# A change to a kernel

A Trainium2 kernel in Tile for eight cores. Each change is traced through the code before it is run; then its result is given, and at the end why.

## The inputs

From the reference program:

~~~python
D_MODEL = 2048
BATCH = 1
SEQ = 512
DEPTH = 2
N_MIXERS = 2
N_SSD_LAYERS = (DEPTH + 1) // 2
N_SB_LAYERS = DEPTH // 2
PLE_DIM = 256
SSD_EXPAND = 2
SSD_D_INNER = SSD_EXPAND * D_MODEL
SSD_HEAD_DIM = 64
SSD_N_HEADS = SSD_D_INNER // SSD_HEAD_DIM
SSD_N_GROUPS = 8
SSD_HEADS_PER_GROUP = SSD_N_HEADS // SSD_N_GROUPS
SSD_D_STATE = 128
SSD_D_CONV = 4
SSD_CHUNK = 128
SSD_CONV_DIM = SSD_D_INNER + 2 * SSD_N_GROUPS * SSD_D_STATE
SSD_IN_DIM = SSD_D_INNER + SSD_CONV_DIM + SSD_N_HEADS
SB_HEAD_DIM = 128
SB_N_HEADS = D_MODEL // SB_HEAD_DIM
SB_WIDTH = SB_N_HEADS * SB_HEAD_DIM
SB_QBLOCK = 128
NORM_EPS = 1e-6
GATED_NORM_EPS = 1e-5
kernel_name = "ssd_stickbreaking_interleaved_ple"
_drawn_inputs = setup_float32
def setup_float32(seed: int = 0) -> dict:
    key = jax.random.key(0)
    ks = jax.random.split(key, 24)
    f32 = jnp.float32
    nrm = lambda k, shape, sc: jax.random.normal(k, shape, f32) * sc
    dt0 = jnp.exp(jax.random.uniform(ks[7], (N_SSD_LAYERS, SSD_N_HEADS), f32)
                  * (math.log(0.1) - math.log(0.001)) + math.log(0.001))
    return {
        "x": nrm(ks[0], (BATCH, SEQ, D_MODEL), 1.0),
        "p": nrm(ks[1], (DEPTH, BATCH, SEQ, PLE_DIM), 1.0),
        "norm_w": 1.0 + nrm(ks[2], (DEPTH, D_MODEL), 0.02),
        "ssd_in_w": nrm(ks[3], (N_SSD_LAYERS, D_MODEL, SSD_IN_DIM), D_MODEL ** -0.5),
        "ssd_conv_w": nrm(ks[4], (N_SSD_LAYERS, SSD_D_CONV, SSD_CONV_DIM), SSD_D_CONV ** -0.5),
        "ssd_conv_b": nrm(ks[5], (N_SSD_LAYERS, SSD_CONV_DIM), 0.02),
        "ssd_dt_bias": dt0 + jnp.log(-jnp.expm1(-dt0)),
        "ssd_a_log": jnp.log(jax.random.uniform(ks[8], (N_SSD_LAYERS, SSD_N_HEADS), f32, 1.0, 16.0)),
        "ssd_d": 1.0 + nrm(ks[9], (N_SSD_LAYERS, SSD_N_HEADS), 0.02),
        "ssd_gnorm_w": 1.0 + nrm(ks[10], (N_SSD_LAYERS, SSD_D_INNER), 0.02),
        "ssd_out_w": nrm(ks[11], (N_SSD_LAYERS, SSD_D_INNER, D_MODEL), SSD_D_INNER ** -0.5),
        "sb_in_w": nrm(ks[12], (N_SB_LAYERS, D_MODEL, 4 * SB_WIDTH), D_MODEL ** -0.5),
        "sb_qn_w": 1.0 + nrm(ks[13], (N_SB_LAYERS, SB_HEAD_DIM), 0.02),
        "sb_kn_w": 1.0 + nrm(ks[14], (N_SB_LAYERS, SB_HEAD_DIM), 0.02),
        "sb_out_w": nrm(ks[15], (N_SB_LAYERS, SB_WIDTH, D_MODEL), SB_WIDTH ** -0.5),
        "ple_norm_w": 1.0 + nrm(ks[16], (DEPTH, D_MODEL), 0.02),
        "ple_gate_w": nrm(ks[17], (DEPTH, D_MODEL, D_MODEL), D_MODEL ** -0.5),
        "ple_proj_w": nrm(ks[18], (DEPTH, PLE_DIM, D_MODEL), 0.5 * PLE_DIM ** -0.5),
    }
def setup_float32(seed=0):
    import zlib
    import numpy as np
    out = dict(_drawn_inputs(seed))
    spreads = {}
    factors = {'ssd_conv_b': 2.789,
     'ssd_d': 5.352,
     'ssd_gnorm_w': 4.082,
     'sb_qn_w': 8.0,
     'sb_kn_w': 8.0,
     'ple_norm_w': 8.0}
    for name, (base, spread) in spreads.items():
        noise = np.random.default_rng([zlib.crc32(name.encode()), seed]).standard_normal(out[name].shape)
        drawn = base * np.exp(spread * noise) if base else spread * noise
        out[name] = __import__('jax').numpy.asarray(drawn.astype(out[name].dtype))
    for name, factor in factors.items():
        out[name] = (out[name] * factor).astype(out[name].dtype)
    return out
def setup_inputs():
    return {k: jnp.asarray(v).astype(jnp.bfloat16) for k, v in setup_float32(0).items()}
~~~

## The kernel

This version passes the check below.

~~~python
from concourse import bass, mybir
from concourse.masks import make_identity
BF = mybir.dt.bfloat16
F32 = mybir.dt.float32
ACT = mybir.ActivationFunctionType
ALU = mybir.AluOpType
GROUPS = [list(range(8))]
NCH = 4
L = 128
D = 2048
KT = 16
EPS = 1e-6
GEPS = 1e-5
def input_shard_spec():
    ax = ("core_a", "core_b", "hbm")
    return {
        "x": (None, None, ax),
        "norm_w": (None, ax),
        "ssd_dt_bias": (None, ax),
        "ssd_a_log": (None, ax),
        "ssd_d": (None, ax),
        "ssd_gnorm_w": (None, ax),
        "ssd_out_w": (None, None, ax),
        "sb_out_w": (None, None, ax),
        "ple_norm_w": (None, ax),
        "ple_gate_w": (None, None, ax),
        "ple_proj_w": (None, None, ax),
    }
def bc_in(ap, n):
    p, m = ap.shape
    return ap.unsqueeze(2).to_broadcast([p, m, n])
def bc_mid(ap, n):
    p, m = ap.shape
    return ap.unsqueeze(1).to_broadcast([p, n, m])
def kernel(tc, ins, outs):
    nc = tc.nc
    ins = {k: v[tuple(slice(None) for _ in v.shape)] for k, v in ins.items()}
    V, S, P, T, SP = nc.vector, nc.scalar, nc.gpsimd, nc.tensor, nc.sync
    pid_sp = nc.sync.partition_id()
    pid_ac = nc.scalar.partition_id()
    x = ins["x"][0]
    in_w = ins["ssd_in_w"][0]
    sb_w = ins["sb_in_w"][0]
    out = outs[0][0]
    P0_cm = tc.tile_pool(name="keep", bufs=1)
    P0 = P0_cm.__enter__()
    work_cm = tc.tile_pool(name="work", bufs=2)
    work = work_cm.__enter__()
    ps_mm_cm = tc.tile_pool(name="psmm", bufs=4, space=bass.MemoryType.PSUM)
    ps_mm = ps_mm_cm.__enter__()
    ps_tp_cm = tc.tile_pool(name="pstp", bufs=2, space=bass.MemoryType.PSUM)
    ps_tp = ps_tp_cm.__enter__()
    ps_sm_cm = tc.tile_pool(name="pssm", bufs=2, space=bass.MemoryType.PSUM)
    ps_sm = ps_sm_cm.__enter__()
    def mm(shape):
        return ps_mm.tile(shape, F32, name="mm", tag="mm")
    def tpp(shape):
        return ps_tp.tile(shape, BF, name="tp", tag="tp")
    def smp(shape):
        return ps_sm.tile(shape, F32, name="sm", tag="sm")
    def f520(nm):
        return work.tile([128, 520], F32, name=nm, tag="f520", bufs=5)
    def b512(nm):
        return work.tile([128, 512], BF, name=nm, tag="b512", bufs=8)
    def f256(nm):
        return work.tile([128, 256], F32, name=nm, tag="f256", bufs=4)
    def b256(nm):
        return work.tile([128, 256], BF, name=nm, tag="b256", bufs=5)
    def heads(ap):
        return ap.rearrange("p (h d) -> p h d", h=8)
    ygat = [P0.tile([128, 8, 4, L], BF, name=f"ygat{c}") for c in range(NCH)]
    agp = [P0.tile([128, 2, 8, 129], F32, name=f"agp{i}") for i in range(2)]
    agat = [agp[c // 2][:, c % 2] for c in range(NCH)]
    bgat = [P0.tile([128, 8, 129], F32, name=f"bgat{c}")[:] for c in range(NCH)]
    ogat = [ygat[c][:, :, 0:2, :] for c in range(NCH)]
    W_out = P0.tile([128, 32, 256], BF, name="W_out")
    W_pr = P0.tile([128, 4, 256], BF, name="W_pr")
    W_g0 = P0.tile([128, KT, 256], BF, name="W_g0")
    W_x = P0.tile([128, KT, 512], BF, name="W_x")
    W_bc = P0.tile([128, 2, KT, 128], BF, name="W_bc")
    W_z = P0.tile([128, KT, 512], BF, name="W_z")
    W_dt = P0.tile([128, KT, 8], BF, name="W_dt")
    W_vg = W_x
    W_qk = [P0.tile([128, 8, 512], BF, name="W_qk0")[:], W_bc[:].rearrange("p a k c -> p (a k c)").rearrange("p (k c) -> p k c", c=512)]
    wz = W_z[:].rearrange("p k c -> p (k c)").rearrange("p (a k c) -> p a k c", a=2, c=256)
    W_so, W_g1 = wz[:, 0], wz[:, 1]
    h = P0.tile([128, NCH, 256], F32, name="h")
    p_sb = h[:].bitcast(BF).rearrange("p c (l f) -> p (c l) f", l=2)
    xs = P0.tile([128, NCH, 256], BF, name="xs")
    pph = P0.tile([128, 2 * NCH, 256], BF, name="pph")
    ident = P0.tile([128, 128], BF, name="ident")
    one_bf = P0.tile([1, 128], BF, name="one_bf")
    qk_w = P0.tile([128, 1], F32, name="qk_w")
    U_bf = P0.tile([128, 128], BF, name="U_bf")
    SL_bf = P0.tile([128, 128], BF, name="SL_bf")
    mats = P0.tile([128, 3, 128], F32, name="mats")
    nhalf = P0.tile([128, 8], F32, name="nhalf")
    halfc = P0.tile([128, 1], F32, name="halfc")
    cols = P0.tile([128, 64], F32, name="cols")
    rows24 = P0.tile([128, 24], F32, name="rows24")
    diagD = P0.tile([128, 4, 128], BF, name="diagD")
    rb = P0.tile([128, 512], F32, name="rb")
    xpre = P0.tile([128, 6, 259], BF, name="xpre")
    dec = [P0.tile([128, 8, 128], BF, name=f"dec{c}") for c in range(NCH)]
    stf = P0.tile([128, 512], F32, name="stf")
    stage = P0.tile([40, 128], BF, name="stage")
    nstage = P0.tile([4, 128], BF, name="nstage")
    srow = P0.tile([1, 24], BF, name="srow")
    dt = P0.tile([128, NCH * 8], F32, name="dt")
    adt = P0.tile([128, NCH * 8], F32, name="adt")
    ex = P0.tile([128, 3, NCH * 8], F32, name="ex")
    dv = P0.tile([128, 4, NCH * 8], F32, name="dv")
    ea = P0.tile([128, 8], F32, name="ea")
    kT = P0.tile([128, 2, 512], BF, name="kT")
    vv = P0.tile([128, NCH, 256], BF, name="vv")
    order_cm = tc.manual_schedule()
    order_cm.__enter__()
    sbv = sb_w.rearrange("(k p) (j c) -> p k j c", p=128, j=4)
    cw, cb = ins["ssd_conv_w"][0], ins["ssd_conv_b"]
    NW0, NW1, PN, GN, CW, CB, QN = 0, 2, 4, 8, 12, 36, 42
    def row(c0, n):
        return stage[c0 - 4:c0 - 4 + n, :]
    def load_x(q):
        return SP.dma_start(
            out=W_x[:, :, q * 256:(q + 1) * 256],
            in_=in_w[:, bass.ds(pid_sp * 512 + 4096 + q * 256, 256)].rearrange("(k p) c -> p k c", p=128),
        )
    SP.dma_start(out=xs[:], in_=x.rearrange("(c p) f -> p c f", p=128))
    S.dma_start(out=nstage[:], in_=ins["norm_w"].rearrange("l (k p) -> (l k) p", p=128))
    P.dma_start(out=srow[:, 0:8], in_=ins["ssd_dt_bias"])
    P.dma_start(out=srow[:, 8:16], in_=ins["ssd_a_log"])
    P.dma_start(out=srow[:, 16:24], in_=ins["ssd_d"])
    SP.dma_start(out=row(PN, 4), in_=ins["ple_norm_w"].rearrange("l (k p) -> (l k) p", p=128))
    SP.dma_start(out=row(GN, 4), in_=ins["ssd_gnorm_w"][0].rearrange("(k p) -> k p", p=128))
    for t in range(4):
        S.dma_start(out=row(CW + 4 * t, 4), in_=cw[t, bass.ds(pid_ac * 512, 512)].rearrange("(k p) -> k p", p=128))
    S.dma_start(out=row(CW + 16, 4), in_=cw[:, bass.ds(pid_ac * 128 + 4096, 128)])
    S.dma_start(out=row(CW + 20, 4), in_=cw[:, bass.ds(pid_ac * 128 + 5120, 128)])
    SP.dma_start(out=row(QN, 1), in_=ins["sb_qn_w"])
    SP.dma_start(out=row(QN + 1, 1), in_=ins["sb_kn_w"])
    SP.dma_start(out=row(CB, 4), in_=cb[0, bass.ds(pid_sp * 512, 512)].rearrange("(k p) -> k p", p=128))
    SP.dma_start(out=row(CB + 4, 1), in_=cb[:, bass.ds(pid_sp * 128 + 4096, 128)])
    SP.dma_start(out=row(CB + 5, 1), in_=cb[:, bass.ds(pid_sp * 128 + 5120, 128)])
    load_x(0)
    def load_rest(after):
        d = SP.dma_start(out=W_dt[:], in_=in_w[:, bass.ds(pid_sp * 8 + 10240, 8)].rearrange("(k p) c -> p k c", p=128))
        tc.add_manual_dep(d.ins, after.ins.name, mybir.DependencyInfo(mybir.DependencyClass.Sync, mybir.DependencyReason.DATA), reason="the gathers go first")
        load_x(1)
        for i in range(2):
            SP.dma_start(out=W_bc[:, i], in_=in_w[:, bass.ds(pid_sp * 128 + 8192 + 1024 * i, 128)].rearrange("(k p) c -> p k c", p=128))
        for q in range(2):
            SP.dma_start(
                out=W_z[:, q * 8:(q + 1) * 8, :],
                in_=in_w[q * 1024:(q + 1) * 1024, bass.ds(pid_sp * 512, 512)].rearrange("(k p) c -> p k c", p=128),
            )
        for q in range(4):
            SP.dma_start(
                out=W_out[:, q * 8:(q + 1) * 8, :],
                in_=ins["ssd_out_w"][0, q * 1024:(q + 1) * 1024, :].rearrange("(k p) c -> p k c", p=128),
            )
        SP.dma_start(out=W_pr[:], in_=ins["ple_proj_w"].rearrange("l (k p) c -> p (l k) c", p=128))
        SP.dma_start(out=p_sb, in_=ins["p"].rearrange("l b (c q) f -> q (l b c) f", q=128))
        for q in range(2):
            SP.dma_start(out=W_g0[:, q * 8:(q + 1) * 8, :], in_=ins["ple_gate_w"][0, q * 1024:(q + 1) * 1024, :].rearrange("(k p) c -> p k c", p=128))
        for j in range(2):
            SP.dma_start(out=W_qk[0][:, :, j * 256:(j + 1) * 256], in_=sbv[:, 0:8, j, bass.ds(pid_sp * 256, 256)])
    def load_vg():
        for j in range(2):
            SP.dma_start(out=W_vg[:, :, j * 256:(j + 1) * 256], in_=sbv[:, :, 2 + j, bass.ds(pid_sp * 256, 256)])
    def load_k():
        for j in range(2):
            SP.dma_start(out=W_qk[1][:, :, j * 256:(j + 1) * 256], in_=sbv[:, 8:16, j, bass.ds(pid_sp * 256, 256)])
    def load_tail():
        for q in range(2):
            SP.dma_start(out=W_so[:, q * 8:(q + 1) * 8, :], in_=ins["sb_out_w"][0, q * 1024:(q + 1) * 1024, :].rearrange("(k p) c -> p k c", p=128))
        for q in range(2):
            SP.dma_start(out=W_g1[:, q * 8:(q + 1) * 8, :], in_=ins["ple_gate_w"][1, q * 1024:(q + 1) * 1024, :].rearrange("(k p) c -> p k c", p=128))
    make_identity(nc, ident[:])
    V.memset(nhalf[:], -0.5)
    V.memset(halfc[:], 0.5)
    V.memset(mats[:], 1.0)
    V.memset(one_bf[:], 1.0)
    P.affine_select(out=mats[:, 0, :], in_=mats[:, 0, :], pattern=[[1, 128]], compare_op=ALU.is_ge, fill=0.0, base=0, channel_multiplier=-1)
    P.affine_select(out=mats[:, 1, :], in_=mats[:, 1, :], pattern=[[-1, 128]], compare_op=ALU.is_gt, fill=0.0, base=0, channel_multiplier=1)
    tps = tpp([128, 4])
    T.transpose(tps[:], nstage[:], ident[0:4, 0:4])
    V.tensor_copy(cols[:, 0:4], tps[:])
    def tapcol(t, j):
        i = CW + (4 * t + j if j < 4 else 16 + 4 * (j - 4) + t)
        return cols[:, i:i + 1]
    cc_cm = tc.collective(
        replica_groups=GROUPS,
        shared_outs=[t[:] for t in (*ygat, *agp)] + bgat,
        sems=7 * NCH,
    )
    cc = cc_cm.__enter__()
    sems = iter(cc.sems)
    def bcast(dst, src, pat):
        sem = next(sems)
        inc = cc.remote_dma_broadcast_einops(dst, src, remote_sem=sem, repeat=pat)
        cc.wait_inc(sem, inc, acquire=[dst])
    def rstd_of(dst, src, n, scale, eps):
        m = work.tile([128, 8], F32, name="rst", tag="rst", bufs=4)
        V.tensor_scalar(m[:, 0:n], src, scale, eps, op0=ALU.mult, op1=ALU.add)
        P.tensor_tensor(out=dst, in0=m[:, 0:n], in1=nhalf[:, 0:n], op=ALU.pow)
    def send_pay(src, sq, wcol):
        pay = work.tile([128, 129], F32, name="pay", tag="pay", bufs=4)
        junk = b256("junk")
        pt = tpp([128, 2, 128])
        for j in range(2):
            T.transpose(pt[:, j, :], src[:, j * 128:(j + 1) * 128], ident[:])
        S.activation(junk[:], sq, ACT.Square, accum_out=pay[:, 128:129])
        last = V.tensor_tensor(pay[:, 0:128].bitcast(BF).rearrange("p (j t) -> p j t", j=2), pt[:], bc_in(cols[:, wcol:wcol + 2], 128), op=ALU.mult)
        return pay, last
    def send(src, sq, wcol, gat):
        pay, last = send_pay(src, sq, wcol)
        bcast(gat, pay[:], "R p f -> S p R f")
        return last
    def recv_rstd(c, gat, scale, eps, nm):
        ssum = work.tile([128, 1], F32, name="ssum", tag="ssum")
        V.tensor_reduce(ssum[:], gat[c][:, :, 128:129].rearrange("p r o -> p (r o)"), axis=mybir.AxisListType.X, op=ALU.add)
        r = work.tile([128, 1], F32, name=nm, tag=nm, bufs=4)
        rstd_of(r[:], ssum[:], 1, scale, eps)
        return r
    def hview(gat, c, kk):
        return gat[c][:, kk // 2, (kk % 2) * 64:(kk % 2) * 64 + 64].bitcast(BF)
    for c in range(NCH):
        last = send(xs[:, c, :], xs[:, c, :], NW0, agat[c])
    load_rest(last)
    V.tensor_copy(U_bf[:], mats[:, 0, :])
    V.tensor_copy(SL_bf[:], mats[:, 1, :])
    V.memset(xpre[:, :, 0:3], 0.0)
    tps = tpp([128, 40])
    T.transpose(tps[:], stage[:], ident[0:40, 0:40])
    V.tensor_copy(cols[:, 4:44], tps[:])
    V.tensor_scalar(qk_w[:], cols[:, QN:QN + 1], cols[:, QN + 1:QN + 2], 128.0 ** -0.5, op0=ALU.mult, op1=ALU.mult)
    rps = smp([128, 24])
    T.matmul(rps[:], lhsT=one_bf[:], rhs=srow[:], start=True, stop=True)
    V.tensor_copy(rows24[:], rps[:])
    for j in range(4):
        P.tensor_tensor(out=diagD[:, j, :].rearrange("p (a d) -> p a d", a=2), in0=ident[:].rearrange("p (a d) -> p a d", a=2), in1=bc_in(rows24[:, 16 + 2 * j:18 + 2 * j], 64), op=ALU.mult)
    rx = []
    def norm_rows(c):
        r = recv_rstd(c, agat, 1.0 / D, EPS, "rx")
        rx.append(r)
        dg = work.tile([128, 129], F32, name="dg", tag="pay", bufs=4)
        V.tensor_scalar(dg[:, 0:128], ident[:], r[:], None, op0=ALU.mult)
        ps = smp([128, 128])
        T.matmul(ps[:], lhsT=mats[:, 2, :], rhs=dg[:, 0:128], start=True, stop=True)
        S.activation(rb[:, c * L:(c + 1) * L], ps[:], ACT.Copy)
    def decays():
        dtp = smp([128, NCH, 8])
        for c in range(NCH):
            for k in range(KT):
                T.matmul(dtp[:, c, :], lhsT=hview(agat, c, k), rhs=W_dt[:, k, :], start=(k == 0), stop=(k == KT - 1))
            V.scalar_tensor_tensor(dv[:, 0, c * 8:(c + 1) * 8], dtp[:, c, :], rx[c][:], rows24[:, 0:8], op0=ALU.mult, op1=ALU.add)
        S.activation(dv[:, 1, :], dv[:, 0, :], ACT.Abs)
        S.activation(dv[:, 2, :], dv[:, 1, :], ACT.Exp, scale=-1.0)
        S.activation(dv[:, 3, :], dv[:, 2, :], ACT.Ln, bias=1.0)
        S.activation(ea[:], rows24[:, 8:16], ACT.Exp)
        V.scalar_tensor_tensor(dt[:], dv[:, 0, :], 0.0, dv[:, 3, :], op0=ALU.max, op1=ALU.add)
        V.scalar_tensor_tensor(adt[:].rearrange("p (c h) -> p c h", c=NCH), dt[:].rearrange("p (c h) -> p c h", c=NCH), -1.0, bc_mid(ea[:], NCH), op0=ALU.mult, op1=ALU.mult)
    def decay_cols():
        exs = smp([128, 3, NCH * 8])
        for i in range(3):
            T.matmul(exs[:, i, :], lhsT=mats[:, i, :], rhs=adt[:], start=True, stop=True)
        S.activation(ex[:], exs[:], ACT.Exp)
    def decay_mat(c):
        rh = f520("rh")[:].bitcast(BF)[:, 0:1024]
        rh3 = heads(rh)
        (V if c % 2 else P).tensor_tensor(out=rh3, in0=bc_mid(U_bf[:], 8), in1=bc_in(adt[:, c * 8:(c + 1) * 8], 128), op=ALU.mult)
        for q in range(2):
            sg = smp([128, 4, 128])
            T.matmul(sg[:], lhsT=SL_bf[:], rhs=rh3[:, q * 4:(q + 1) * 4, :], start=True, stop=True)
            S.activation(dec[c][:, q * 4:(q + 1) * 4, :], sg[:], ACT.Exp)
    xbc = {}
    zs = {}
    accs = {}
    def xproj(hf, j):
        t0 = hf * 256
        if hf not in xbc:
            xbc[hf] = work.tile([128, 6, 256], BF, name="xbc", tag="xbc", bufs=2)
        ps = mm([128, 256])
        for k in range(KT):
            w = W_x[:, k, j * 128:(j + 1) * 128] if j < 4 else W_bc[:, j - 4, k, :]
            T.matmul(ps[:], lhsT=w, rhs=agp[hf][:, :, k // 2, (k % 2) * 64:(k % 2) * 64 + 64].bitcast(BF), start=(k == 0), stop=(k == KT - 1))
        if hf == 1:
            V.tensor_copy(xpre[:, j, 0:3], xpre[:, j, 256:259])
        V.tensor_tensor(xpre[:, j, 3:259], ps[:], rb[:, t0:t0 + 256], op=ALU.mult)
        acc = f256("acc")
        S.activation(acc[:], xpre[:, j, 3:259], ACT.Identity, scale=tapcol(3, j), bias=cols[:, CB + j:CB + j + 1])
        for t in range(3):
            V.scalar_tensor_tensor(acc[:], xpre[:, j, t:t + 256], tapcol(t, j), acc[:], op0=ALU.mult, op1=ALU.add)
        accs[hf, j] = acc
    def silu(hf, j):
        S.activation(xbc[hf][:, j, :], accs[hf, j][:], ACT.Silu)
    def zproj(c):
        ps = mm([128, 512])
        for k in range(KT):
            T.matmul(ps[:], lhsT=hview(agat, c, k), rhs=W_z[:, k, :], start=(k == 0), stop=(k == KT - 1))
        z = b512("z")
        S.activation(z[:], ps[:], ACT.Silu, scale=rx[c][:])
        zs[c] = z
    def embed(lc):
        pp_ = tpp([128, 2, 128])
        for j in range(2):
            T.transpose(pp_[:, j, :], p_sb[:, lc, j * 128:(j + 1) * 128], ident[:])
        pT = b256("pT")
        S.activation(pT[:].rearrange("p (j t) -> p j t", j=2), pp_[:], ACT.Copy)
        yield
        ps = smp([128, 256])
        for j in range(2):
            T.matmul(ps[:], lhsT=pT[:, j * 128:(j + 1) * 128], rhs=W_pr[:, (lc // NCH) * 2 + j, :], start=(j == 0), stop=(j == 1))
        S.activation(pph[:, lc, :], ps[:], ACT.Copy, scale=0.5)
        yield
    stb = {}
    def scan_chunk(c):
        hf, o = c // 2, (c % 2) * 128
        xb = xbc[hf]
        dt_c = dt[:, c * 8:(c + 1) * 8]
        sp = smp([128, 128])
        T.matmul(sp[:], lhsT=xb[:, 4, o:o + 128], rhs=xb[:, 5, o:o + 128], start=True, stop=True)
        pt = tpp([128, 5, 128])
        for j in range(5):
            T.transpose(pt[:, j, :], xb[:, j, o:o + 128], ident[:])
        scm = b256("scm")
        V.tensor_tensor(scm[:, 0:128], sp[:], U_bf[:], op=ALU.mult)
        M = dec[c]
        V.tensor_tensor(M[:], dec[c][:], bc_mid(scm[:, 0:128], 8), op=ALU.mult)
        xdt = b512("xdt")
        V.tensor_tensor(heads(xdt[:]), pt[:, 0:4, :].rearrange("p j (a d) -> p (j a) d", a=2), bc_in(dt_c, 64), op=ALU.mult)
        if c < NCH - 1:
            Bt = b256("Bt")
            S.activation(Bt[:, 0:128], pt[:, 4, :], ACT.Copy)
            xde = b512("xde")
            P.tensor_tensor(out=heads(xde[:]), in0=heads(xdt[:]), in1=bc_in(ex[:, 1, c * 8:(c + 1) * 8], 64), op=ALU.mult)
        yield
        yd = mm([128, 512])
        for j in range(4):
            T.matmul(yd[:, j * 128:(j + 1) * 128], lhsT=xb[:, j, o:o + 128], rhs=diagD[:, j, :], start=(j == 0), stop=False, skip_group_check=True)
        for hh in range(8):
            T.matmul(yd[:, hh * 64:(hh + 1) * 64], lhsT=M[:, hh, :], rhs=xdt[:, hh * 64:(hh + 1) * 64], start=False, stop=(hh == 7), skip_group_check=True)
        y = b512("y")
        if c > 0:
            yo = mm([128, 512])
            T.matmul(yo[:], lhsT=xb[:, 5, o:o + 128], rhs=stb[c][:], start=True, stop=True)
            t1 = f520("t1")[:, 0:512]
            V.tensor_tensor(heads(t1), heads(yo[:]), bc_in(ex[:, 0, c * 8:(c + 1) * 8], 64), op=ALU.mult)
            V.tensor_tensor(t1, t1, yd[:], op=ALU.add)
            V.tensor_tensor(y[:], t1, zs[c][:], op=ALU.mult)
        else:
            V.tensor_tensor(y[:], yd[:], zs[c][:], op=ALU.mult)
        yn = b512("yn")
        gss = work.tile([128, 1], F32, name="gss", tag="gss")
        S.activation(yn[:], y[:], ACT.Square, accum_out=gss[:])
        rg = work.tile([128, 1], F32, name="rg", tag="rg")
        rstd_of(rg[:], gss[:], 1, 1.0 / 512, GEPS)
        V.tensor_scalar(yn[:], y[:], rg[:], None, op0=ALU.mult)
        yield
        if c < NCH - 1:
            if c > 0:
                P.tensor_tensor(out=heads(stf[:]), in0=heads(stf[:]), in1=bc_in(ex[:, 2, c * 8:(c + 1) * 8], 64), op=ALU.mult)
            cs = mm([128, 512])
            T.matmul(cs[:], lhsT=Bt[:, 0:128], rhs=xde[:], start=True, stop=True)
            nb = b512("stb")
            if c == 0:
                S.activation(nb[:], cs[:], ACT.Copy)
                V.tensor_copy(stf[:], cs[:])
            else:
                V.tensor_tensor(stf[:], stf[:], cs[:], op=ALU.add)
                S.activation(nb[:], stf[:], ACT.Copy)
            stb[c + 1] = nb
        yield
        pt2 = tpp([128, 4, 128])
        for j in range(4):
            T.transpose(pt2[:, j, :], yn[:, j * 128:(j + 1) * 128], ident[:])
        yp = b512("yp")[:].rearrange("p (j t) -> p j t", j=4)
        V.tensor_tensor(yp, pt2[:], bc_in(cols[:, GN:GN + 4], 128), op=ALU.mult)
        bcast(ygat[c][:], yp, "R p b t -> S p R b t")
        yield
    def send_h(c, wcol, gat):
        hb = b256("hb")
        V.tensor_copy(hb[:], h[:, c, :])
        yield
        send(hb[:], h[:, c, :], wcol, gat[c])
        yield
    def out_proj0(c):
        ps = mm([128, 256])
        for kk in range(32):
            T.matmul(ps[:], lhsT=ygat[c][:, kk // 4, kk % 4, :], rhs=W_out[:, kk, :], start=(kk == 0), stop=(kk == 31))
        V.tensor_tensor(h[:, c, :], ps[:], xs[:, c, :], op=ALU.add)
        yield from send_h(c, PN, agat)
    def gate(c, layer, W_g):
        rh = recv_rstd(c, agat, 4.0 / D, 4.0 * EPS, "rgate")
        ps = mm([128, 256])
        for kk in range(KT):
            T.matmul(ps[:], lhsT=hview(agat, c, kk), rhs=W_g[:, kk, :], start=(kk == 0), stop=(kk == KT - 1))
        th = f256("th")
        S.activation(th[:], ps[:], ACT.Tanh, scale=rh[:])
        V.scalar_tensor_tensor(th[:], th[:], 1.0, pph[:, layer * NCH + c, :], op0=ALU.add, op1=ALU.mult)
        return th
    def gate0(c):
        th = gate(c, 0, W_g0)
        V.tensor_tensor(h[:, c, :], h[:, c, :], th[:], op=ALU.add)
        yield from send_h(c, NW1, bgat)
    qTs, gsl = {}, {}
    def in_proj1(c):
        r = recv_rstd(c, bgat, 1.0 / D, EPS, "rsb")
        qk = mm([128, 512])
        for kk in range(KT):
            T.matmul(qk[:], lhsT=hview(bgat, c, kk), rhs=W_qk[kk // 8][:, kk % 8, :], start=(kk == 0), stop=(kk == KT - 1))
        ss4 = work.tile([128, 4], F32, name="ss4", tag="ss4")
        junk = b512("junk5")
        for i in range(4):
            S.activation(junk[:, i * 128:(i + 1) * 128], qk[:, i * 128:(i + 1) * 128], ACT.Square, scale=r[:], accum_out=ss4[:, i:i + 1])
        r4 = work.tile([128, 4], F32, name="r4", tag="r4")
        rstd_of(r4[:], ss4[:], 4, 1.0 / 128, EPS)
        V.tensor_scalar(r4[:], r4[:], r[:], None, op0=ALU.mult)
        qkn = b512("qkn")
        V.tensor_tensor(qkn[:].rearrange("p (i d) -> p i d", i=4), qk[:].rearrange("p (i d) -> p i d", i=4), bc_in(r4[:], 128), op=ALU.mult)
        yield
        vg = mm([128, 512])
        for kk in range(KT):
            T.matmul(vg[:], lhsT=hview(bgat, c, kk), rhs=W_vg[:, kk, :], start=(kk == 0), stop=(kk == KT - 1))
        S.activation(vv[:, c, :], vg[:, 0:256], ACT.Copy, scale=r[:])
        gs = f256("gs")
        S.activation(gs[:], vg[:, 256:512], ACT.Silu, scale=r[:])
        gsl[c] = gs
        yield
        pt = tpp([128, 4, 128])
        for i in range(4):
            T.transpose(pt[:, i, :], qkn[:, i * 128:(i + 1) * 128], ident[:])
        qT = b256("qT")
        V.tensor_scalar(qT[:].rearrange("p (i t) -> p i t", i=2), pt[:, 0:2, :], qk_w[:], None, op0=ALU.mult)
        V.tensor_copy(kT[:, :, c * L:(c + 1) * L], pt[:, 2:4, :])
        qTs[c] = qT
        yield
    def attend(c):
        Wd = (c + 1) * L
        po = smp([128, 256])
        atts = []
        for hd in range(2):
            sc = mm([128, 512])
            T.matmul(sc[:, 0:Wd], lhsT=qTs[c][:, hd * 128:(hd + 1) * 128], rhs=kT[:, hd, 0:Wd], start=True, stop=True)
            th = f520("ath")
            S.activation(th[:, 0:Wd], sc[:, 0:Wd], ACT.Tanh, scale=0.5)
            P.affine_select(out=th[:, Wd - 128:Wd], in_=th[:, Wd - 128:Wd], pattern=[[-1, 128]], compare_op=ALU.is_gt, fill=-1.0, base=0, channel_multiplier=1)
            om = f520("om")
            V.tensor_scalar(om[:, 0:Wd], th[:, 0:Wd], -1.0, 1.0, op0=ALU.mult, op1=ALU.add)
            V.memset(om[:, Wd:Wd + 1], 1.0)
            V.tensor_tensor_scan(om[:, 0:Wd][:, ::-1], om[:, 0:Wd][:, ::-1], halfc[:].to_broadcast([128, Wd]), 1.0, op0=ALU.mult, op1=ALU.mult)
            att = b512("att")
            V.scalar_tensor_tensor(att[:, 0:Wd], th[:, 0:Wd], 1.0, om[:, 1:Wd + 1], op0=ALU.add, op1=ALU.mult)
            atts.append(att)
        yield
        aTs = []
        for hd in range(2):
            pt = tpp([128, 4, 128])
            for b in range(c + 1):
                T.transpose(pt[:, b, :], atts[hd][:, b * 128:(b + 1) * 128], ident[:])
            aT = b512("aT")[:].rearrange("p (b t) -> p b t", b=4)
            S.activation(aT[:, 0:c + 1, :], pt[:, 0:c + 1, :], ACT.Copy, scale=0.5)
            aTs.append(aT)
            yield
        for hd in range(2):
            for b in range(c + 1):
                T.matmul(po[:, hd * 128:(hd + 1) * 128], lhsT=aTs[hd][:, b, :], rhs=vv[:, b, hd * 128:(hd + 1) * 128], start=(b == 0), stop=(b == c))
        og = b256("og")
        V.tensor_tensor(og[:], po[:], gsl[c][:], op=ALU.mult)
        yield
        pt = tpp([128, 2, 128])
        for j in range(2):
            T.transpose(pt[:, j, :], og[:, j * 128:(j + 1) * 128], ident[:])
        op_ = b256("opay")[:].rearrange("p (j t) -> p j t", j=2)
        V.tensor_copy(op_, pt[:])
        bcast(ogat[c], op_, "R p b t -> S p R b t")
        yield
    def out_proj1(c):
        ps = mm([128, 256])
        for kk in range(KT):
            T.matmul(ps[:], lhsT=ogat[c][:, kk // 2, kk % 2, :], rhs=W_so[:, kk, :], start=(kk == 0), stop=(kk == KT - 1))
        V.tensor_tensor(h[:, c, :], h[:, c, :], ps[:], op=ALU.add)
        yield from send_h(c, PN + 2, agat)
    def gate1(c):
        th = gate(c, 1, W_g1)
        fp = work.tile([128, 129], F32, name="fp", tag="pay", bufs=4)[:, 0:128]
        V.tensor_tensor(fp.bitcast(BF), h[:, c, :], th[:], op=ALU.add)
        dst = bgat[c][:, :, 0:128]
        bcast(dst, fp, "R p f -> S p R f")
        SP.dma_start(out=out[c * L:(c + 1) * L, :].rearrange("p (r f) -> p r f", r=8), in_=dst.bitcast(BF))
        yield
    def xz(hf, j):
        xproj(hf, j)
        silu(hf, j)
    sc = [None] * NCH
    o0, g0, i1, at, o1, g1 = ([f(c) for c in range(NCH)] for f in (out_proj0, gate0, in_proj1, attend, out_proj1, gate1))
    em = [embed(lc) for lc in range(2 * NCH)]
    def start_scan(c):
        sc[c] = scan_chunk(c)
        next(sc[c])
    norm_rows(0)
    norm_rows(1)
    xproj(0, 0)
    xproj(0, 1)
    norm_rows(2)
    norm_rows(3)
    decays()
    xproj(0, 2)
    decay_cols()
    decay_mat(0)
    decay_mat(1)
    xproj(0, 3)
    decay_mat(2)
    decay_mat(3)
    for j in range(4):
        silu(0, j)
    xz(0, 4)
    xz(0, 5)
    zproj(0)
    start_scan(0)
    start_scan(1)
    zproj(1)
    next(sc[0])
    next(sc[0])
    xz(1, 0)
    next(sc[1])
    next(sc[1])
    xz(1, 1)
    next(sc[0])
    xz(1, 2)
    next(sc[1])
    xz(1, 3)
    load_vg()
    xz(1, 4)
    xz(1, 5)
    load_k()
    for lc in range(2 * NCH):
        next(em[lc])
        if lc:
            next(em[lc - 1])
    next(em[7])
    next(o0[0])
    zproj(2)
    next(o0[0])
    start_scan(2)
    start_scan(3)
    next(o0[1])
    next(sc[2])
    next(sc[2])
    next(o0[1])
    zproj(3)
    load_tail()
    next(g0[0])
    next(sc[3])
    next(sc[3])
    next(sc[2])
    next(g0[0])
    next(g0[1])
    next(sc[3])
    next(g0[1])
    next(i1[0])
    next(i1[0])
    next(o0[2])
    next(i1[0])
    next(o0[2])
    next(at[0])
    next(o0[3])
    next(o0[3])
    next(i1[1])
    next(at[0])
    next(at[0])
    next(g0[2])
    next(at[0])
    next(i1[1])
    next(at[0])
    next(g0[2])
    next(g0[3])
    next(i1[1])
    next(g0[3])
    next(i1[2])
    next(at[1])
    next(i1[2])
    next(at[1])
    next(at[1])
    next(i1[3])
    next(at[1])
    next(i1[2])
    next(at[1])
    next(at[2])
    next(i1[3])
    next(i1[3])
    next(at[3])
    next(o1[0])
    next(o1[0])
    next(at[2])
    next(at[2])
    next(o1[1])
    next(at[2])
    next(o1[1])
    next(at[3])
    next(at[3])
    next(at[2])
    next(at[3])
    next(g1[0])
    next(at[3])
    next(g1[1])
    next(o1[2])
    next(o1[2])
    next(o1[3])
    next(o1[3])
    next(g1[2])
    next(g1[3])
    order_cm.__exit__(None, None, None)
    cc_cm.__exit__(None, None, None)
    for cm in (ps_sm_cm, ps_tp_cm, ps_mm_cm, work_cm, P0_cm):
        cm.__exit__(None, None, None)
~~~

## The check

Each version is built for the chip and then run in the instruction-level simulator with its race detector on. The run must end, and the outputs must be finite and agree with the reference within bounds. A version can fail by a data race, a semaphore race, a deadlock, NaN or inf, wrong values, a read of memory that it has not written, or a refusal by the build. The simulator fills memory that was never written with NaN and refuses most reads of bytes that still belong to an earlier tile. Tile gives a tile its slot at its first write; tiles of one tag take their slots in the order in which the code first writes them, while other ready work may be reordered; a deadlock over slots is found when the kernel is built. The race detector takes semaphore waits and drains, with what follows from them, as order. Queue order serves between TensorE's matmuls and transposes, except in the row-tile case below; on another engine it does not order a compute instruction's write after an earlier compute instruction's read, whatever the distance. It also counts as data races, when nothing orders them, two engines on one PSUM bank and 32-partition quadrant, reads included; two matmuls from different row tiles of one tiling mode into one bank and quadrant; and two Pool instructions in which different Q7 cores both read or both write the same 16 partitions, the cores being counted from each operand's start partition. A wait on an engine's compute instruction covers its earlier compute instructions. Most reads of SBUF or PSUM bytes last written under another tensor's name are refused, padding included.

## Change 1, to the kernel above

~~~diff
--- before.py
+++ after.py
@@ -95,6 +95,7 @@
     SL_bf = P0.tile([128, 128], BF, name="SL_bf")
     mats = P0.tile([128, 3, 128], F32, name="mats")
     nhalf = P0.tile([128, 8], F32, name="nhalf")
+    pad = P0.tile([128, 1], F32, name="pad")
     halfc = P0.tile([128, 1], F32, name="halfc")
     cols = P0.tile([128, 64], F32, name="cols")
     rows24 = P0.tile([128, 24], F32, name="rows24")
@@ -130,6 +131,8 @@
     P.dma_start(out=srow[:, 0:8], in_=ins["ssd_dt_bias"])
     P.dma_start(out=srow[:, 8:16], in_=ins["ssd_a_log"])
     P.dma_start(out=srow[:, 16:24], in_=ins["ssd_d"])
+    load_x(0)
+    SP.dma_start(out=W_dt[:], in_=in_w[:, bass.ds(pid_sp * 8 + 10240, 8)].rearrange("(k p) c -> p k c", p=128))
     SP.dma_start(out=row(PN, 4), in_=ins["ple_norm_w"].rearrange("l (k p) -> (l k) p", p=128))
     SP.dma_start(out=row(GN, 4), in_=ins["ssd_gnorm_w"][0].rearrange("(k p) -> k p", p=128))
     for t in range(4):
@@ -141,11 +144,9 @@
     SP.dma_start(out=row(CB, 4), in_=cb[0, bass.ds(pid_sp * 512, 512)].rearrange("(k p) -> k p", p=128))
     SP.dma_start(out=row(CB + 4, 1), in_=cb[:, bass.ds(pid_sp * 128 + 4096, 128)])
     SP.dma_start(out=row(CB + 5, 1), in_=cb[:, bass.ds(pid_sp * 128 + 5120, 128)])
-    load_x(0)
     def load_rest(after):
-        d = SP.dma_start(out=W_dt[:], in_=in_w[:, bass.ds(pid_sp * 8 + 10240, 8)].rearrange("(k p) c -> p k c", p=128))
+        d = load_x(1)
         tc.add_manual_dep(d.ins, after.ins.name, mybir.DependencyInfo(mybir.DependencyClass.Sync, mybir.DependencyReason.DATA), reason="the gathers go first")
-        load_x(1)
         for i in range(2):
             SP.dma_start(out=W_bc[:, i], in_=in_w[:, bass.ds(pid_sp * 128 + 8192 + 1024 * i, 128)].rearrange("(k p) c -> p k c", p=128))
         for q in range(2):
@@ -203,19 +204,17 @@
         m = work.tile([128, 8], F32, name="rst", tag="rst", bufs=4)
         V.tensor_scalar(m[:, 0:n], src, scale, eps, op0=ALU.mult, op1=ALU.add)
         P.tensor_tensor(out=dst, in0=m[:, 0:n], in1=nhalf[:, 0:n], op=ALU.pow)
-    def send_pay(src, sq, wcol):
+    def send_sq(sq):
         pay = work.tile([128, 129], F32, name="pay", tag="pay", bufs=4)
         junk = b256("junk")
+        S.activation(junk[:], sq, ACT.Square, accum_out=pay[:, 128:129])
+        return pay
+    def send_rows(pay, src, wcol, gat):
         pt = tpp([128, 2, 128])
         for j in range(2):
             T.transpose(pt[:, j, :], src[:, j * 128:(j + 1) * 128], ident[:])
-        S.activation(junk[:], sq, ACT.Square, accum_out=pay[:, 128:129])
-        last = V.tensor_tensor(pay[:, 0:128].bitcast(BF).rearrange("p (j t) -> p j t", j=2), pt[:], bc_in(cols[:, wcol:wcol + 2], 128), op=ALU.mult)
-        return pay, last
-    def send(src, sq, wcol, gat):
-        pay, last = send_pay(src, sq, wcol)
+        V.tensor_tensor(pay[:, 0:128].bitcast(BF).rearrange("p (j t) -> p j t", j=2), pt[:], bc_in(cols[:, wcol:wcol + 2], 128), op=ALU.mult)
         bcast(gat, pay[:], "R p f -> S p R f")
-        return last
     def recv_rstd(c, gat, scale, eps, nm):
         ssum = work.tile([128, 1], F32, name="ssum", tag="ssum")
         V.tensor_reduce(ssum[:], gat[c][:, :, 128:129].rearrange("p r o -> p (r o)"), axis=mybir.AxisListType.X, op=ALU.add)
@@ -225,20 +224,21 @@
     def hview(gat, c, kk):
         return gat[c][:, kk // 2, (kk % 2) * 64:(kk % 2) * 64 + 64].bitcast(BF)
     for c in range(NCH):
-        last = send(xs[:, c, :], xs[:, c, :], NW0, agat[c])
-    load_rest(last)
-    V.tensor_copy(U_bf[:], mats[:, 0, :])
-    V.tensor_copy(SL_bf[:], mats[:, 1, :])
-    V.memset(xpre[:, :, 0:3], 0.0)
-    tps = tpp([128, 40])
-    T.transpose(tps[:], stage[:], ident[0:40, 0:40])
-    V.tensor_copy(cols[:, 4:44], tps[:])
-    V.tensor_scalar(qk_w[:], cols[:, QN:QN + 1], cols[:, QN + 1:QN + 2], 128.0 ** -0.5, op0=ALU.mult, op1=ALU.mult)
-    rps = smp([128, 24])
-    T.matmul(rps[:], lhsT=one_bf[:], rhs=srow[:], start=True, stop=True)
-    V.tensor_copy(rows24[:], rps[:])
-    for j in range(4):
-        P.tensor_tensor(out=diagD[:, j, :].rearrange("p (a d) -> p a d", a=2), in0=ident[:].rearrange("p (a d) -> p a d", a=2), in1=bc_in(rows24[:, 16 + 2 * j:18 + 2 * j], 64), op=ALU.mult)
+        send_rows(send_sq(xs[:, c, :]), xs[:, c, :], NW0, agat[c])
+    load_rest(P.memset(pad[:], 0.0))
+    def setup_cols():
+        V.tensor_copy(U_bf[:], mats[:, 0, :])
+        V.tensor_copy(SL_bf[:], mats[:, 1, :])
+        V.memset(xpre[:, :, 0:3], 0.0)
+        tps = tpp([128, 40])
+        T.transpose(tps[:], stage[:], ident[0:40, 0:40])
+        V.tensor_copy(cols[:, 4:44], tps[:])
+        V.tensor_scalar(qk_w[:], cols[:, QN:QN + 1], cols[:, QN + 1:QN + 2], 128.0 ** -0.5, op0=ALU.mult, op1=ALU.mult)
+        rps = smp([128, 24])
+        T.matmul(rps[:], lhsT=one_bf[:], rhs=srow[:], start=True, stop=True)
+        V.tensor_copy(rows24[:], rps[:])
+        for j in range(4):
+            P.tensor_tensor(out=diagD[:, j, :].rearrange("p (a d) -> p a d", a=2), in0=ident[:].rearrange("p (a d) -> p a d", a=2), in1=bc_in(rows24[:, 16 + 2 * j:18 + 2 * j], 64), op=ALU.mult)
     rx = []
     def norm_rows(c):
         r = recv_rstd(c, agat, 1.0 / D, EPS, "rx")
@@ -268,7 +268,7 @@
     def decay_mat(c):
         rh = f520("rh")[:].bitcast(BF)[:, 0:1024]
         rh3 = heads(rh)
-        (V if c % 2 else P).tensor_tensor(out=rh3, in0=bc_mid(U_bf[:], 8), in1=bc_in(adt[:, c * 8:(c + 1) * 8], 128), op=ALU.mult)
+        P.tensor_tensor(out=rh3, in0=bc_mid(U_bf[:], 8), in1=bc_in(adt[:, c * 8:(c + 1) * 8], 128), op=ALU.mult)
         for q in range(2):
             sg = smp([128, 4, 128])
             T.matmul(sg[:], lhsT=SL_bf[:], rhs=rh3[:, q * 4:(q + 1) * 4, :], start=True, stop=True)
@@ -284,6 +284,10 @@
         for k in range(KT):
             w = W_x[:, k, j * 128:(j + 1) * 128] if j < 4 else W_bc[:, j - 4, k, :]
             T.matmul(ps[:], lhsT=w, rhs=agp[hf][:, :, k // 2, (k % 2) * 64:(k % 2) * 64 + 64].bitcast(BF), start=(k == 0), stop=(k == KT - 1))
+        accs[hf, j] = ps
+    def conv(hf, j):
+        t0 = hf * 256
+        ps = accs[hf, j]
         if hf == 1:
             V.tensor_copy(xpre[:, j, 0:3], xpre[:, j, 256:259])
         V.tensor_tensor(xpre[:, j, 3:259], ps[:], rb[:, t0:t0 + 256], op=ALU.mult)
@@ -353,9 +357,6 @@
         yn = b512("yn")
         gss = work.tile([128, 1], F32, name="gss", tag="gss")
         S.activation(yn[:], y[:], ACT.Square, accum_out=gss[:])
-        rg = work.tile([128, 1], F32, name="rg", tag="rg")
-        rstd_of(rg[:], gss[:], 1, 1.0 / 512, GEPS)
-        V.tensor_scalar(yn[:], y[:], rg[:], None, op0=ALU.mult)
         yield
         if c < NCH - 1:
             if c > 0:
@@ -371,6 +372,11 @@
                 S.activation(nb[:], stf[:], ACT.Copy)
             stb[c + 1] = nb
         yield
+        rg = work.tile([128, 1], F32, name="rg", tag="rg")
+        rstd_of(rg[:], gss[:], 1, 1.0 / 512, GEPS)
+        yield
+        V.tensor_scalar(yn[:], y[:], rg[:], None, op0=ALU.mult)
+        yield
         pt2 = tpp([128, 4, 128])
         for j in range(4):
             T.transpose(pt2[:, j, :], yn[:, j * 128:(j + 1) * 128], ident[:])
@@ -381,8 +387,9 @@
     def send_h(c, wcol, gat):
         hb = b256("hb")
         V.tensor_copy(hb[:], h[:, c, :])
-        yield
-        send(hb[:], h[:, c, :], wcol, gat[c])
+        pay = send_sq(h[:, c, :])
+        yield
+        send_rows(pay, hb[:], wcol, gat[c])
         yield
     def out_proj0(c):
         ps = mm([128, 256])
@@ -390,17 +397,18 @@
             T.matmul(ps[:], lhsT=ygat[c][:, kk // 4, kk % 4, :], rhs=W_out[:, kk, :], start=(kk == 0), stop=(kk == 31))
         V.tensor_tensor(h[:, c, :], ps[:], xs[:, c, :], op=ALU.add)
         yield from send_h(c, PN, agat)
-    def gate(c, layer, W_g):
+    def gate(c, W_g):
         rh = recv_rstd(c, agat, 4.0 / D, 4.0 * EPS, "rgate")
         ps = mm([128, 256])
         for kk in range(KT):
             T.matmul(ps[:], lhsT=hview(agat, c, kk), rhs=W_g[:, kk, :], start=(kk == 0), stop=(kk == KT - 1))
         th = f256("th")
         S.activation(th[:], ps[:], ACT.Tanh, scale=rh[:])
-        V.scalar_tensor_tensor(th[:], th[:], 1.0, pph[:, layer * NCH + c, :], op0=ALU.add, op1=ALU.mult)
         return th
     def gate0(c):
-        th = gate(c, 0, W_g0)
+        th = gate(c, W_g0)
+        yield
+        V.scalar_tensor_tensor(th[:], th[:], 1.0, pph[:, c, :], op0=ALU.add, op1=ALU.mult)
         V.tensor_tensor(h[:, c, :], h[:, c, :], th[:], op=ALU.add)
         yield from send_h(c, NW1, bgat)
     qTs, gsl = {}, {}
@@ -413,15 +421,16 @@
         junk = b512("junk5")
         for i in range(4):
             S.activation(junk[:, i * 128:(i + 1) * 128], qk[:, i * 128:(i + 1) * 128], ACT.Square, scale=r[:], accum_out=ss4[:, i:i + 1])
+        yield
+        vg = mm([128, 512])
+        for kk in range(KT):
+            T.matmul(vg[:], lhsT=hview(bgat, c, kk), rhs=W_vg[:, kk, :], start=(kk == 0), stop=(kk == KT - 1))
         r4 = work.tile([128, 4], F32, name="r4", tag="r4")
         rstd_of(r4[:], ss4[:], 4, 1.0 / 128, EPS)
+        yield
         V.tensor_scalar(r4[:], r4[:], r[:], None, op0=ALU.mult)
         qkn = b512("qkn")
         V.tensor_tensor(qkn[:].rearrange("p (i d) -> p i d", i=4), qk[:].rearrange("p (i d) -> p i d", i=4), bc_in(r4[:], 128), op=ALU.mult)
-        yield
-        vg = mm([128, 512])
-        for kk in range(KT):
-            T.matmul(vg[:], lhsT=hview(bgat, c, kk), rhs=W_vg[:, kk, :], start=(kk == 0), stop=(kk == KT - 1))
         S.activation(vv[:, c, :], vg[:, 0:256], ACT.Copy, scale=r[:])
         gs = f256("gs")
         S.activation(gs[:], vg[:, 256:512], ACT.Silu, scale=r[:])
@@ -437,23 +446,25 @@
         yield
     def attend(c):
         Wd = (c + 1) * L
-        po = smp([128, 256])
-        atts = []
+        ths, atts, aTs = [], [], []
         for hd in range(2):
             sc = mm([128, 512])
             T.matmul(sc[:, 0:Wd], lhsT=qTs[c][:, hd * 128:(hd + 1) * 128], rhs=kT[:, hd, 0:Wd], start=True, stop=True)
             th = f520("ath")
             S.activation(th[:, 0:Wd], sc[:, 0:Wd], ACT.Tanh, scale=0.5)
             P.affine_select(out=th[:, Wd - 128:Wd], in_=th[:, Wd - 128:Wd], pattern=[[-1, 128]], compare_op=ALU.is_gt, fill=-1.0, base=0, channel_multiplier=1)
+            ths.append(th)
+        yield
+        for hd in range(2):
+            th = ths[hd]
             om = f520("om")
+            V.memset(om[:, Wd:Wd + 1], 1.0)
             V.tensor_scalar(om[:, 0:Wd], th[:, 0:Wd], -1.0, 1.0, op0=ALU.mult, op1=ALU.add)
-            V.memset(om[:, Wd:Wd + 1], 1.0)
             V.tensor_tensor_scan(om[:, 0:Wd][:, ::-1], om[:, 0:Wd][:, ::-1], halfc[:].to_broadcast([128, Wd]), 1.0, op0=ALU.mult, op1=ALU.mult)
             att = b512("att")
             V.scalar_tensor_tensor(att[:, 0:Wd], th[:, 0:Wd], 1.0, om[:, 1:Wd + 1], op0=ALU.add, op1=ALU.mult)
             atts.append(att)
-        yield
-        aTs = []
+            yield
         for hd in range(2):
             pt = tpp([128, 4, 128])
             for b in range(c + 1):
@@ -462,6 +473,7 @@
             S.activation(aT[:, 0:c + 1, :], pt[:, 0:c + 1, :], ACT.Copy, scale=0.5)
             aTs.append(aT)
             yield
+        po = smp([128, 256])
         for hd in range(2):
             for b in range(c + 1):
                 T.matmul(po[:, hd * 128:(hd + 1) * 128], lhsT=aTs[hd][:, b, :], rhs=vv[:, b, hd * 128:(hd + 1) * 128], start=(b == 0), stop=(b == c))
@@ -482,134 +494,88 @@
         V.tensor_tensor(h[:, c, :], h[:, c, :], ps[:], op=ALU.add)
         yield from send_h(c, PN + 2, agat)
     def gate1(c):
-        th = gate(c, 1, W_g1)
+        th = gate(c, W_g1)
+        yield
+        V.scalar_tensor_tensor(th[:], th[:], 1.0, pph[:, NCH + c, :], op0=ALU.add, op1=ALU.mult)
         fp = work.tile([128, 129], F32, name="fp", tag="pay", bufs=4)[:, 0:128]
         V.tensor_tensor(fp.bitcast(BF), h[:, c, :], th[:], op=ALU.add)
         dst = bgat[c][:, :, 0:128]
         bcast(dst, fp, "R p f -> S p R f")
         SP.dma_start(out=out[c * L:(c + 1) * L, :].rearrange("p (r f) -> p r f", r=8), in_=dst.bitcast(BF))
         yield
-    def xz(hf, j):
-        xproj(hf, j)
-        silu(hf, j)
-    sc = [None] * NCH
     o0, g0, i1, at, o1, g1 = ([f(c) for c in range(NCH)] for f in (out_proj0, gate0, in_proj1, attend, out_proj1, gate1))
     em = [embed(lc) for lc in range(2 * NCH)]
-    def start_scan(c):
-        sc[c] = scan_chunk(c)
-        next(sc[c])
-    norm_rows(0)
-    norm_rows(1)
+    sc = {}
+    def run(order):
+        for step in order.split():
+            name, c = step[:2], int(step[2])
+            if name == "sc" and c not in sc:
+                sc[c] = scan_chunk(c)
+            next({"sc": sc, "o0": o0, "g0": g0, "i1": i1, "at": at, "o1": o1, "g1": g1, "em": em}[name][c])
     xproj(0, 0)
+    for c in range(NCH):
+        norm_rows(c)
     xproj(0, 1)
-    norm_rows(2)
-    norm_rows(3)
+    setup_cols()
     decays()
+    conv(0, 0)
     xproj(0, 2)
     decay_cols()
     decay_mat(0)
+    conv(0, 1)
+    xproj(0, 3)
     decay_mat(1)
-    xproj(0, 3)
+    conv(0, 2)
+    xproj(0, 4)
     decay_mat(2)
+    conv(0, 3)
+    xproj(0, 5)
     decay_mat(3)
-    for j in range(4):
+    conv(0, 4)
+    conv(0, 5)
+    for j in range(6):
         silu(0, j)
-    xz(0, 4)
-    xz(0, 5)
     zproj(0)
-    start_scan(0)
-    start_scan(1)
+    run("sc0 sc1")
     zproj(1)
-    next(sc[0])
-    next(sc[0])
-    xz(1, 0)
-    next(sc[1])
-    next(sc[1])
-    xz(1, 1)
-    next(sc[0])
-    xz(1, 2)
-    next(sc[1])
-    xz(1, 3)
+    run("sc0 sc0")
+    xproj(1, 0)
+    run("sc0")
+    conv(1, 0)
+    run("sc1 sc1 sc0")
+    xproj(1, 1)
+    run("sc1 sc0")
+    conv(1, 1)
+    silu(1, 0)
+    run("sc1")
+    xproj(1, 2)
+    run("sc1")
+    conv(1, 2)
+    silu(1, 1)
+    xproj(1, 3)
     load_vg()
-    xz(1, 4)
-    xz(1, 5)
+    conv(1, 3)
+    silu(1, 2)
+    run("em0 em1 em0 em1")
+    xproj(1, 4)
+    conv(1, 4)
+    silu(1, 3)
+    run("em2 em3 em2 em3")
+    xproj(1, 5)
     load_k()
-    for lc in range(2 * NCH):
-        next(em[lc])
-        if lc:
-            next(em[lc - 1])
-    next(em[7])
-    next(o0[0])
+    conv(1, 5)
+    silu(1, 4)
+    run("em4 em5 em4 em5 o00")
+    silu(1, 5)
+    run("em6 em7 em6 em7")
     zproj(2)
-    next(o0[0])
-    start_scan(2)
-    start_scan(3)
-    next(o0[1])
-    next(sc[2])
-    next(sc[2])
-    next(o0[1])
+    run("o00 sc2 o01 sc2 sc2 sc2 o01 sc3")
     zproj(3)
     load_tail()
-    next(g0[0])
-    next(sc[3])
-    next(sc[3])
-    next(sc[2])
-    next(g0[0])
-    next(g0[1])
-    next(sc[3])
-    next(g0[1])
-    next(i1[0])
-    next(i1[0])
-    next(o0[2])
-    next(i1[0])
-    next(o0[2])
-    next(at[0])
-    next(o0[3])
-    next(o0[3])
-    next(i1[1])
-    next(at[0])
-    next(at[0])
-    next(g0[2])
-    next(at[0])
-    next(i1[1])
-    next(at[0])
-    next(g0[2])
-    next(g0[3])
-    next(i1[1])
-    next(g0[3])
-    next(i1[2])
-    next(at[1])
-    next(i1[2])
-    next(at[1])
-    next(at[1])
-    next(i1[3])
-    next(at[1])
-    next(i1[2])
-    next(at[1])
-    next(at[2])
-    next(i1[3])
-    next(i1[3])
-    next(at[3])
-    next(o1[0])
-    next(o1[0])
-    next(at[2])
-    next(at[2])
-    next(o1[1])
-    next(at[2])
-    next(o1[1])
-    next(at[3])
-    next(at[3])
-    next(at[2])
-    next(at[3])
-    next(g1[0])
-    next(at[3])
-    next(g1[1])
-    next(o1[2])
-    next(o1[2])
-    next(o1[3])
-    next(o1[3])
-    next(g1[2])
-    next(g1[3])
+    run("sc2 g00 sc3 sc3 sc3 sc2 g00 g01 g00 sc3 g01")
+    run("i10 sc3 g01 i10 o02 i10 i10 o02 at0 o03 at0 at0 g02 o03 at0 at0 g02 i11 g02 at0 g03 at0 i11 g03 g03 i11")
+    run("i12 i11 at1 i12 at1 at1 i12 i13 i12 at1 at1 at2 i13 at1 at1 at2 at2 i13 i13 at3")
+    run("o10 at2 at2 at3 at2 o10 at3 o11 at2 at3 at3 o11 g10 at3 g10 at3 g10 g11 g11 o12 o12 o13 o13 g12 g12 g13 g13".replace("g10 g11", "g11", 1))
     order_cm.__exit__(None, None, None)
     cc_cm.__exit__(None, None, None)
     for cm in (ps_sm_cm, ps_tp_cm, ps_mm_cm, work_cm, P0_cm):
~~~

### Trace

1. Hunks in order.
 - New tile `pad` [128,1] in `keep`.
 - `load_x(0)` and the `W_dt` load move ahead of the stage rows. `load_rest` starts with `load_x(1)`, which gets the manual dependency.
 - `send_pay`/`send` become `send_sq` (tags pay, b256) and `send_rows` (pstp).
 - The dependency source becomes `P.memset(pad)`; the setup code becomes `setup_cols()`.
 - `decay_mat` always multiplies on Pool.
 - `xproj` splits into matmuls (tag mm) and `conv` (tag f256).
 - `scan_chunk` gets two more yields.
 - `send_h`, `gate`, `in_proj1` and `attend` move work across yields; `po` is taken later.
 - The step list becomes `run(...)` strings, and six `conv` calls precede six `silu` calls for half 0.

2. `pad` and loads. `pad` is written by Pool and read by nobody; it is SBUF, legal for Pool. `load_rest` returns nothing that is used, and `load_x` does `return SP.dma_start(...)`, so `d.ins` exists. Are W_dt and W_x still loaded before their readers? W_dt is written before `decays()`, W_x half 0 before `xproj(0, 0)`, and half 1 (columns 256..511) in `load_rest`, before `xproj(0, 2)`. Each reader uses the same tile names, so tracked dependencies make it wait. Closed.

3. `cols`. `setup_cols()` now runs after `xproj(0, 1)`. Early readers of `cols` are the first sends with NW0 = 0 (columns 0..1), filled from `nstage` before them. Columns 4..43 are first read by `conv(0, 0)`, after `setup_cols()`. `rows24` is first read in `decays()`, also after it. `U_bf` and `SL_bf` are first used in `decay_mat`. `norm_rows` uses `mats` and `ident` only, both set earlier. Closed.

4. Generator counts. `scan_chunk` has six yields. sc0: 1+2+1+1+1 = 6, the last in "sc1 sc0"; sc1: 1+2+1+1+1 = 6. sc1's second step reads `stb[1]`, written in sc0's third step, already passed. sc2: 4+1+1 = 6; sc3: 1+3+1+1 = 6, with `stb[3]` from sc2's third step ahead of sc3's second. `attend` has seven yields; at0, at1, at2 and at3 each appear seven times. `in_proj1` has four, and i10..i13 each appear four times. `gate0` has three; g00..g03 match. The last string's `.replace("g10 g11", "g11", 1)` removes one `g10`, leaving two for `gate1`'s two yields. No StopIteration, and no final step is lost.

5. Remote reuse of `agat`. Can a peer's o0 broadcast land in `agat[0]` while this core still reads the first rows? The broadcast needs all eight cores' `ygat[0]`; each is sent after its scan 0, which needs `xproj(0, *)`, `decays()` and `zproj(0)`. For chunk 1, `zproj(1)` feeds `zs[1]`, hence `ygat[1]`. Causally ordered.

6. PSUM tag mm, 4 slots. `xproj(0,0)`, `(0,1)`, then `conv(0,0)`, `xproj(0,2)`, `conv(0,1)`: at most three tiles are open. In "i12 i11 at1 i12": qk2, two scores, vg2 make four, and the scores are released by their Tanh in the same step. `po` is first written at its matmul either way. Closed.

7. Tag b512, 8 slots, around scans 0 and 1. At sc1's second step: xdt1, xde1, z1, y0, yn0 and stb1 are live, then y1 and yn1: eight. xdt1 is freed by the `yd` matmuls, z1 by the y1 product and stb1 by `yo`, all ahead of the next first write, stb[2]. Closed. Tag f520: two `ath` and two `om` per chunk against 5 slots, with at2's finished before at3's start. Closed.

8. Tag f256: `def f256(nm): return work.tile(..., tag="f256", bufs=4)`, not changed. Each `conv` does `acc = f256("acc")`, first written by `S.activation(acc[:], xpre[:, j, 3:259], ACT.Identity, ...)` and last read by `silu`, `S.activation(xbc[hf][:, j, :], accs[hf, j][:], ACT.Silu)`. How many are open at once in half 0?
 - conv(0,0): slot 0. conv(0,1): slot 1. conv(0,2): slot 2. conv(0,3): slot 3. No silu has been written yet.
 - conv(0,4): fifth acc. Its slot can only be one whose acc has had its last reader, `silu(0, j)` for some j in 0..3.
 - conv(0,5): sixth, likewise.
 - `for j in range(6): silu(0, j)` comes after both.
 The earlier version ran four accumulators, then four silus, then `xz(0, 4)` and `xz(0, 5)`, so it never had more than four open.

9. Can something free a slot sooner? Both the Identity write of acc(0,4) and `silu(0, 0)` are ScalarE instructions. The code lies inside `tc.manual_schedule()`, bound to `order_cm`, from before the loads to the end. If that keeps each engine's written order, the Identity write stands ahead of `silu(0, 0)` and waits for the slot that `silu(0, 0)` releases; the Trainium skill gives ScalarE a strict FIFO queue, so the silu cannot overtake. That is a cycle, to be found at the build. If instead the scheduler may take ready work while a first write waits, `silu(0, 0)` is ready after the taps and the cycle opens. The body of `manual_schedule` is not printed; the name and the hand-ordered steps indicate written order.

10. Half 1 for contrast: `conv(1, 1)` then `silu(1, 0)`, and so on: two open at most. Later, `th` and `gs` stay within four: gs0 is live until at0's sixth step, with g02's `th` and gs1 beside it. Half 0 is the only place over the count.

11. Other places. `decay_mat` on Pool reads SBUF `U_bf` and `adt`, legal. `send_sq` writes column 128 of `pay` and `send_rows` columns 0..127, so the broadcast reads a fully written tile. Pay tiles held over a yield stay under four.

12. Weighing. Data order, steps and other tags close. The f256 demand of six against four, with the releasing reads behind the waiting write on one engine, is certain if written order holds. The forecast is a slot deadlock at build, with doubt only over the scheduler's freedom.

Verdict before the run: it deadlocks (chance of passing: 15 in 100).

### Result

The version deadlocked.

~~~text
concourse.bass_interp.DeadlockException: Deadlock detected!
Tile acc_551 (needed by I-552, InstActivation from kernel.py::295) is waiting for a slot of tag 'f256' of pool 'work' (bufs=4); all of that tag's slots are held by acc_422, acc_458, acc_489, acc_520.
If the tiles on a line above must be live at the same time, raise bufs= for their tag or give some of them another tag.
Core 0, ins I-553, InstTensorScalarPtr from kernel.py::297 deadlocked waiting for instruction I-552, InstActivation from kernel.py::295 to complete in instruction I-553
Core 0, ins I-554, InstTensorScalarPtr from kernel.py::297 deadlocked waiting for instruction I-553, InstTensorScalarPtr from kernel.py::297 to complete in instruction I-554
Core 0, ins I-555, InstTensorScalarPtr from kernel.py::297 deadlocked waiting for instruction I-554, InstTensorScalarPtr from kernel.py::297 to complete in instruction I-555
Core 0, ins I-556, InstTensorTensor from kernel.py::293 deadlocked waiting for instruction I-555, InstTensorScalarPtr from kernel.py::297 to start in instruction I-556
Core 0, ins I-558, InstActivation from kernel.py::295 deadlocked waiting for instruction I-556, InstTensorTensor from kernel.py::293 to complete in instruction I-558
Core 0, ins I-558, InstActivation from kernel.py::295 deadlocked waiting for instruction I-552, InstActivation from kernel.py::295 to start in instruction I-558
Core 0, ins I-559, InstTensorScalarPtr from kernel.py::297 deadlocked waiting for instruction I-556, InstTensorTensor from kernel.py::293 to complete in instruction I-559
Core 0, ins I-559, InstTensorScalarPtr from kernel.py::297 deadlocked waiting for instruction I-558, InstActivation from kernel.py::295 to complete in instruction I-559
Core 0, ins I-560, InstTensorScalarPtr from kernels/til
~~~

## Trying a fix

Steps 8 and 9 found this: acc_551 is the fifth accumulator, that of conv(0, 4); acc_422, acc_458, acc_489 and acc_520 hold the four f256 slots, released only by later silus. By the printed sizes, two more slots of 1024 bytes would overfill SBUF, so the silus move.

~~~diff
--- before.py
+++ after.py
@@ -532,7 +532,9 @@
     xproj(0, 5)
     decay_mat(3)
+    for j in range(4):
+        silu(0, j)
     conv(0, 4)
     conv(0, 5)
-    for j in range(6):
+    for j in range(4, 6):
         silu(0, j)
     zproj(0)
~~~

Four silus now release their accumulators before conv(0, 4) first writes a fifth, so f256 never needs more than four slots. The silus read finished taps, and no mm tile is held beyond the two of xproj(0, 4) and xproj(0, 5). No space is added. The remaining risk is a later slot or order fault that the early stop hid; a recount of tags b512, b256, f520, pay and mm finds none. Chance of passing: 88 in 100.

The patched version passed the check.

The pass confirms that six accumulators fit four slots once four silus precede `conv(0, 4)`; the patched version was not run on a chip. The patch cures the fault and gives up only the single batch of six silus in half 0. That two more slots "would overfill SBUF" is a sum from printed sizes that no run tested. The code shows no second place that opens more than four `f256` tiles.

## Why change 1 failed

The rule comes from the check's text: a tile takes its slot at its first write, tiles of one tag are first written in code order, and a deadlock over slots is found at the build. Before the change four `xproj` calls, which then held the accumulators too, were followed by four silus, and only then came `xz(0, 4)` and `xz(0, 5)`.

On a chip. The build stops while the instructions are being ordered, so no program exists and nothing reaches a chip.

The trace in hindsight. The forecast was right. Step 8 decided it by counting a fifth accumulator against four slots; step 9 supplied the ScalarE order. Step 9's guess about the unprinted `manual_schedule` is settled by the message, and the patched version passed once four silus stood ahead. Step 3 is false in "uses `mats` and `ident` only": `norm_rows` also reads `agat[c]` and, through `rstd_of`, `nhalf`, both written earlier. It is also false on two first readers: `setup_cols()` itself reads columns 42 and 43 of `cols` for `qk_w`, ahead of `conv(0, 0)`, and reads `rows24` for `diagD`, ahead of `decays()`; both reads stand after the writes. Step 10 is false in "and gs1 beside it": `gs1` is written in `i11`'s third step, after `at0`'s sixth step has read `gs0`. None of these changes the verdict. Step 5 argued only chunks 0 and 1.

To carry over. When a change moves several first writes of one pool tag ahead of the reads that free them, count the tiles open together against `bufs`, and check whether the freeing read has to wait for the blocked write, either because it stands later on the same engine under a manual schedule or through a chain of waits over other engines.
